# A change to a kernel

A Trainium2 kernel in raw Bass. Each change is traced through the code before it is run; then its result is given, and at the end why.

## The inputs

From the reference program:

~~~python
D_MODEL = 1024
BATCH = 1
SEQ = 512
DEPTH = 1
CHUNK = 64
Q_BLOCK = 128
EPS = 1e-6
SB_HEADS = 8
SB_HEAD_DIM = 64
SB_WIDTH = SB_HEADS * SB_HEAD_DIM
MLA_HEADS = 8
MLA_NOPE_DIM = 64
MLA_ROPE_DIM = 32
MLA_V_DIM = 64
MLA_Q_LORA = 384
MLA_KV_LORA = 256
MLA_QK_DIM = MLA_NOPE_DIM + MLA_ROPE_DIM
MLA_WIDTH = MLA_HEADS * MLA_V_DIM
ROPE_THETA = 10000.0
N_BRANCH = 2
IN_SPLIT_SIZES = (SB_WIDTH, SB_WIDTH, SB_WIDTH, SB_WIDTH,
                  MLA_Q_LORA, MLA_KV_LORA, MLA_ROPE_DIM, MLA_WIDTH,
                  N_BRANCH * D_MODEL)
IN_COLS = sum(IN_SPLIT_SIZES)
DEPTH_2 = 2
N_MIXERS = 2
N_HEADS = 16
HEAD_DIM = D_MODEL // N_HEADS
CONV_WIDTH = 3
D_FF = 4 * D_MODEL
PLE_DIM = 256
N_ATTN = (DEPTH_2 + 1) // 2
N_CONV = DEPTH_2 // 2
RMS_EPS = 1e-6
NEG_INF = -1e30
_drawn_inputs = setup_inputs
def setup_inputs(seed=0):
    out = dict(first_inputs(seed))
    for name, value in second_inputs(seed + 1).items():
        if name != "x":
            out[name + "_2"] = value
    return out
def setup_inputs(seed=0):
    import zlib
    import numpy as np
    out = dict(_drawn_inputs(seed))
    spreads = {}
    factors = {'norm_in_g': 8.0, 'b_gate': 5.283, 'q_norm_g': 8.0, 'kv_norm_g': 8.0, 'norm_f_g': 4.138}
    for name, (base, spread) in spreads.items():
        noise = np.random.default_rng([zlib.crc32(name.encode()), seed]).standard_normal(out[name].shape)
        drawn = base * np.exp(spread * noise) if base else spread * noise
        out[name] = __import__('jax').numpy.asarray(drawn.astype(out[name].dtype))
    for name, factor in factors.items():
        out[name] = (out[name] * factor).astype(out[name].dtype)
    return out
~~~

## The kernel

This version passes the check below. Parts that the changes do not touch are left out, as marked.

~~~python
from contextlib import ExitStack
import concourse.bass as bass
import numpy as np
from concourse import mybir
F32 = mybir.dt.float32
F32R = mybir.dt.float32r
ALU = mybir.AluOpType
ACT = mybir.ActivationFunctionType
AX = mybir.AxisListType.X
P = 128
S = 512
D = 1024
KT = D // P
TT = S // P
HD = 64
SB_HEADS = MLA_HEADS = 8
FOX_HEADS = 16
QK = 96
# ... lines 19 to 26 left out
UNIT = 2048
# ... lines 28 to 38 left out
    cols, width = const_offsets()
# ... lines 40 to 80 left out
        self.first = {}
        self.tile = []
        self.end = []
# ... lines 84 to 100 left out
class Place:
    def __init__(self, tab, name, j, i=0, per=0, passes=1, ahead=0):
        assert per % 2 == 0
        self.tab, self.i, self.per, self.passes = tab, i, per, passes
        self.at = tab.first[name] + j + ahead
        self.slot = self.at % 2
        self.exists = self.at < tab.count
        self.u = self.at + per * i
    @property
    def filler(self):
        return isinstance(self.u, int) and self.tab.filler[self.u]
    @property
    def split_cols(self):
        return slice(UNIT // 2, UNIT) if self.filler else slice(0, UNIT)
    @property
    def raw_cols(self):
        return slice(0, UNIT // 2) if self.filler else slice(0, UNIT)
    def column(self, column, v):
        step = 0
        if self.passes > 1 and self.per:
            step = column[v + self.per] - column[v]
            assert all(column[v + self.per * n] == column[v] + step * n for n in range(self.passes))
        return column[v] + step * self.i
    @property
    def landed(self):
        return self.column(self.tab.landed, self.at)
    @property
    def tile(self):
        return self.column(self.tab.tile, self.at)
    @property
    def bank(self):
        assert self.passes == 1 or not self.per or (self.tab.tile[self.at + self.per] - self.tab.tile[self.at]) % 4 == 0
        return self.tab.tile[self.at] % 4
    @property
    def freed(self):
        if self.at < 2:
            return None
        return self.tab.end[self.at - 2] if self.passes == 1 else self.column(self.tab.tile, self.at - 1)
    @property
    def half_freed(self):
        return self.tab.end[self.at - (4 if self.tab.filler[self.at - 2] else 2)]
# ... lines 142 to 149 left out
def hybrid_block_kernel(nc, ins, out):
    tab = UnitTable()
    ccols, cwidth = const_offsets()
    ctx = ExitStack()
    with ctx:
        def sb(name, shape, dt=F32):
# ... lines 156 to 160 left out
        act_a = sb("act_a", [P, 2, KT, S], F32R)
        act_b = sb("act_b", [P, 2, KT, S], F32R)
# ... lines 163 to 174 left out
        tmp = sb("tmp", [P, 4, S])
# ... lines 176 to 186 left out
        banks = [ctx.enter_context(nc.psum_tensor(f"bank{i}", [P, S], F32)) for i in range(8)]
# ... lines 188 to 197 left out
        def wt(i):
            return work[:, bass.ds(i * S, S)]
# ... lines 200 to 211 left out
        tile_done = sem("tile_done")
        tile_read = sem("tile_read")
# ... lines 214 to 227 left out
        silu_done = sem("silu_done")
        gate_out = sem("gate_out")
# ... lines 230 to 239 left out
        pad_zero = sem("pad_zero")
# ... lines 241 to 246 left out
        rope_spread = sem("rope_spread")
# ... lines 248 to 260 left out
        ATT = {}
        for kind in ("sb", "mla", "fox"):
            ATT[kind] = {n: sem(f"{kind}_{n}") for n in (
# ... lines 264 to 275 left out
        STARTS_FREE = {"sb": ("summed", "out", "gathered"),
                       "mla": ("scores", "out", "gathered"),
                       "fox": ("scores", "out", "gathered")}
        HI_STEPS = {"sb": (3, 5), "mla": (3, 3), "fox": (4, 6)}
        def qk_main(a):
# ... lines 281 to 287 stand in the diff
        PE_LAST = ("z0 z1 z2 t0 z3 t1 z4 t2 z5 t3 z6 g0 t4 v0 z7 g1 t5 t6 g2 t7 v1",
                   "z0 z1 z2 t0 z3 g3 t1 z4 t2 z5 g4 t3 z6 t4 v0 z7 g5 t5 t6 g6 t7 v1")
        ACT_LAST = ("e0 e1 s1 e2 p0 e3 w0 o0 p1 e4 o1 p2 e5 o2 p3 e6 s2 p4 e7 p5 o3 p6 p7",
# ... lines 291 to 297 stand in the diff
        Y_SB, Y_GATE0, Y_GATE1 = 0, 16, 8
        LATENTS = (28, 29, 30, 31, 8)
        BESIDE = {"sb": "gate0", "mla": "gate1", "fox": "fox_qk_next"}
        BESIDE_PASSES = {"mla": MLA_HEADS // 4, "fox": FOX_HEADS // 4 - 1}
# ... lines 302 to 310 left out
        def head_values(kind, i, hh):
            width = (FOX_HEADS if kind == "fox" else SB_HEADS) * HD
            v = work[:, TILES[kind]["v"] * S:TILES[kind]["v"] * S + TT * width].rearrange("p (a n) -> p a n", a=TT)
            return v[:, :, bass.ds(2 * HD * i + hh * HD, HD)]
# ... lines 315 to 322 stand in the diff
        HALVED = {"mlp0": (0, 1), "ple_gate0": (0, 1), "conv_in": (1,), "mlp1": (0, 1), "ple_gate1": (0, 1)}
        POOL_ADDS = range(1, 4)
        NORM_ORDER = "m0 a0 m1 m2 l0 m3 l1 m4 l2 a4 l3 w0 m5 a5 l4 m6 a6 l5 m7 a7 l6 l7 w1"
# ... lines 326 to 330 left out
        def stick_hi(act, A, h, r, offset):
# ... lines 332 to 337 left out
            nc.scalar.activation(act_b[:, 0, kt, valid(kt)], tmp[:, kt, valid(kt)], ACT.Copy).then_inc(A["part_hi"], 1)
        @block.sync
        def _(sp):
            def load(pl, dst, src, first=True):
# ... lines 342 to 344 left out
                sp.dma_start(dst, src).then_inc(raw_landed[pl.slot], 16)
# ... lines 346 to 370 left out
            sp.dma_start(wf_raw[:, :].rearrange("p (k n) -> p k n", k=KT),
                         attn_in[:, :, 3 * D:3 * D + FOX_HEADS]).then_inc(late_landed, 16)
# ... lines 373 to 389 left out
            o_sb = by_k(ins["w_o_sb"][0])
# ... lines 391 to 398 left out
                sp.wait_ge(tile_read, tab.end[tab.first["o_sb"] + 1])
# ... lines 400 to 403 left out
            for j in range(2):
                pl = Place(tab, "q_up", j)
                for h in range(4):
                    src = q_up[:, :, QK * (4 * j + h):QK * (4 * j + h + 1)]
# ... lines 408 to 414 left out
            kv_up = ins["w_kv_up"][0].rearrange("(k p) n -> p k n", p=P)
# ... lines 416 to 419 left out
            o_mla = by_k(ins["w_o_mla"][0])
# ... lines 421 to 441 left out
            def embed_gate(layer):
                gate = by_k(ins["w_ple_gate_2"][layer])
# ... lines 444 to 474 left out
            def conv_source(i, j):
                part, half = j % 3, j // 3
# ... lines 477 to 484 left out
            for a in range(TT):
                for half in range(2) if a == TT - 1 else (slice(None),):
                    cols = half if a < TT - 1 else slice(half * D // 2, (half + 1) * D // 2)
                    sp.wait_ge(out_tile, 2 * a + (2 if a < TT - 1 else half + 1))
                    sp.dma_start(out[0, a * P:(a + 1) * P, cols], token_major(OUT_X)[:, a, cols]).then_inc(out_saved, 16)
            sp.wait_ge(out_saved, 16 * (TT + 1))
        @block.tensor
        def _(pe):
            n = Steps()
            def weights(pl, hl, a, b):
                return wsp[:, pl.slot, hl, a:b]
            def bank(pl, m):
                return banks[(pl.bank + m) % 4]
            def empty(tile, m=0):
                if not isinstance(tile, int) or tile + m >= 4:
                    pe.wait_ge(tile_read, tile + m - 3)
            def three(dst, w, a, first, last, done=None):
                nc.tensor.matmul(dst, w[0], a[0], start=first, stop=False)
                nc.tensor.matmul(dst, w[0], a[1], start=False, stop=False)
                mm = nc.tensor.matmul(dst, w[1], a[0], start=False, stop=last)
                if done is not None:
                    mm.then_inc(done, 1)
            def unit(pl, k_tiles, width, m_tiles, x, ready=None, by_tile=False, start=0, whole=None, first_m=0, late=None):
                pe.wait_ge(w_split, pl.u + 1)
                end = whole or k_tiles
                order = [(k, m) for k in range(start, k_tiles) for m in range(first_m, m_tiles)]
                if by_tile:
                    order.sort(key=lambda km: km[1])
                for k, m in order:
                    if late and (k, m) == order[-2]:
                        late()
                    if ready and m == 0:
                        pe.wait_ge(ready[0], ready[1] + k + 1)
                    if k == 0:
                        empty(pl.tile, m)
                    c = k * width + m * P
                    three(bank(pl, m)[:, :], [weights(pl, hl, c, c + P) for hl in (0, 1)],
                          [x(hl, k) for hl in (0, 1)], k == 0, k == end - 1, tile_done if k == end - 1 else None)
            def first_units(name, ready, j=0):
# ... lines 524 to 526 left out
                for part, (pl, half) in enumerate(((a, 0), (b, 0), (a, 1), (b, 1))):
                    if part in halved:
                        pe.wait_ge(half_split, halves - len(halved) + (1 if pl is b else 2))
                    elif not half or part - 2 in halved:
                        pe.wait_ge(w_split, pl.u + 1)
# ... lines 532 to 540 stand in the diff
                            c = k * 256 + m * P
                            three(bank(pl, m)[:, :], [weights(pl, hl, c, c + P) for hl in (0, 1)],
                                  [from_a(hl, k) for hl in (0, 1)], k == 0, k == KT - 1,
                                  tile_done if k == KT - 1 else None)
            def beside(pl, share, read=None, ready=None):
# ... lines 546 to 548 left out
                if ready:
                    pe.wait_ge(ready, share + 1)
                for m in range(2):
                    c = share * 256 + m * P
# ... lines 553 to 564 stand in the diff
                return act_a[:, hl, k, :]
# ... lines 566 to 572 stand in the diff
                        unit(Place(tab, name, j, i, 2, passes), KT, 256, 2, x, ready if j == 0 else None, by_tile=j == 1)
# ... lines 574 to 577 left out
            def statistics(tiles):
                sum_over_features(tiles, tiles).then_inc(stat_done, 1)
                n.add("stat")
# ... lines 581 to 604 left out
            for r, rows in ((0, 120), (1, 37)):
                nc.tensor.transpose(banks[tile % 4][:, 0:rows], vec_raw[0:rows, r, :], ident[0:rows, 0:rows])\
                    .then_inc(tile_done, 1)
                tile += 1
            pe.wait_ge(x_landed, 16)
            for k in range(KT):
# ... lines 611 to 614 left out
                tr.then_inc(tile_done, 1)
# ... lines 616 to 619 left out
            for j in range(2):
                pl = Place(tab, "sb_v", j)
                unit_tokens(pl, KT, from_a, 256, lambda hl, k: weights(pl, hl, k * 256, (k + 1) * 256))
# ... lines 623 to 628 stand in the diff
                for hh in range(2):
# ... lines 630 to 636 stand in the diff
                              [qk(hl)[0:HD, c:S] for hl in (0, 1)], True, last, done)
# ... lines 638 to 673 left out
            pe.wait_ge(A["o_ready"], SB_HEADS // 2)
            statistics(3)
            unit(Place(tab, "o_sb", 0), 4, 512, 4, upper_b, by_tile=True)
            statistics(2)
            unit(Place(tab, "o_sb", 1), 4, 512, 4, upper_b, by_tile=True)
            for j in range(2):
                unit(Place(tab, "q_up", j), 3, 512, 4, from_b, (c_ready, 0) if j == 0 else None, by_tile=True)
            pl = Place(tab, "kv_up", 0)
            pe.wait_ge(w_split, pl.u + 1)
# ... lines 683 to 703 stand in the diff
                    dst = banks[s % 3][:, 0:cols]
# ... lines 705 to 729 left out
                def two_pairs(i, orders=(PE_ORDER, PE_ORDER)):
                    for a in range(2):
                        for what, s in steps(orders[a]):
                            if what != "g":
                                {"z": scores, "t": turn, "v": values}[what](2 * i + a, s)
                            elif orders is PE_LAST:
                                beside(Place(tab, "fox_out", 0), s, tab.extra["fox_out"], A["o_ready"])
                            else:
                                beside(Place(tab, BESIDE[kind], a, i, 2, passes), s)
                passes = BESIDE_PASSES[kind]
# ... lines 740 to 750 stand in the diff
            first_units("fox_qk", n["in"])
            n.add("in", KT)
            tile = tab.extra["fox_v"]
            empty(tile)
            for k in range(KT):
# ... lines 756 to 765 stand in the diff
                tile = tab.extra[name]
                pe.wait_ge(p_landed, 16 * (layer + 1))
                for k in range(2):
# ... lines 769 to 771 left out
                        tr = nc.tensor.transpose(banks[tile % 4][:, a * P:(a + 1) * P], work[:, c:c + P], ident)
# ... lines 773 to 779 stand in the diff
                    project_normed(name, x, ready)
# ... lines 781 to 793 left out
            def mlp(layer):
# ... lines 795 to 798 left out
                def chunk(i, first=False, last=False):
                    if first:
                        first_units(name, base)
                    for j in range(2 if first else 0, 8):
# ... lines 803 to 805 left out
                        else:
                            unit(pl, KT, 256, 2, from_b, (hid_ready, hid + KT * i) if j == 4 else None,
                                 by_tile=last and j == 7, late=begin_statistics if last and j == 7 else None)
# ... lines 809 to 875 left out
        def _(act):
            n = Steps()
            def table(name):
                nc.scalar.preload_act_table_set(name)
            def split(pl):
# ... lines 881 to 883 left out
                if pl.freed is not None:
                    act.wait_ge(tile_done, pl.freed)
                nc.scalar.activation(wsp[:, pl.slot, 0, pl.split_cols], raw[:, pl.slot, pl.raw_cols], ACT.Copy)\
                    .then_inc(w_hi, 1)
            def split_half(name, j, half):
                pl = Place(tab, name, j)
                cols = slice(half * UNIT // 2, (half + 1) * UNIT // 2)
                act.wait_ge(raw_landed[pl.slot], pl.landed)
                act.wait_ge(tile_done, pl.freed if half else pl.half_freed)
                nc.scalar.activation(wsp[:, pl.slot, 0, cols], raw[:, pl.slot, cols], ACT.Copy)\
                    .then_inc(w_hi if half else half_hi, 1)
            def ahead(name, j, i=0, per=0, passes=1):
                split(Place(tab, name, j, i, per, passes, ahead=1))
            def square(src, k, parity):
                if not isinstance(k, int) or k >= 2:
                    act.wait_ge(sq_added, n["added"] + k - 1)
                nc.scalar.activation(sq[:, parity, :], src, ACT.Square).then_inc(sq_done, 1)
# ... lines 901 to 903 left out
            def norm_input(gain, order, following=None, meanwhile=None):
                base, x0 = n["in"], n["x"]
                for what, k in steps(order):
                    if what == "h":
                        if order is FIRST_ORDER:
                            act.wait_ge(tile_read, 2 + k + 1)
                        else:
                            act.wait_ge(x_ready, x0 + k + 1)
# ... lines 912 to 931 left out
            def squares_of(name, tiles_at, following=None, split_before=0):
                for j in range(4):
# ... lines 934 to 936 left out
                    for m in range(2):
                        if j == 3 and m == 1 and following:
                            split_half(following, 1, 0)
                        act.wait_ge(tile_read, pl.tile + m + 1)
# ... lines 941 to 950 stand in the diff
            norm_input(G_IN, FIRST_ORDER, following="sb_qk")
            ahead("sb_qk", 1)
            make_rstd(rstd[:, :], D)
            for j in range(2, 4):
# ... lines 955 to 973 stand in the diff
                q, k = (head_rows(kind, which, i, hh) for which in "qk")
                scale = SCALE[kind]
                if moved(kind, hh):
                    at = sum(HI_STEPS[kind]) * i + HI_STEPS[kind][0]
                    act.wait_ge(A["staged"], 3 * (2 * i + 1))
                    nc.scalar.activation(moved_rows("q"), q, ACT.Copy, scale=scale).then_inc(A["stage_hi"], 1)
                    nc.scalar.activation(moved_rows("k"), k, ACT.Copy).then_inc(A["stage_hi"], 1)
                    act.wait_ge(A["stage_hi"], at + 2)
                    q, k, scale = moved_rows("q"), moved_rows("k"), 1.0
                nc.scalar.activation(qk(0)[0:rows, :], q, ACT.Copy, scale=scale).then_inc(A["stage_hi"], 1)
                nc.scalar.activation(qk(2)[0:rows, :], k, ACT.Copy).then_inc(A["stage_hi"], 1)
                if not first:
                    act.wait_ge(A["out"], FREE + 2 * i + hh - 1)
                if kind == "fox":
# ... lines 988 to 995 stand in the diff
                    for r, kt in enumerate(reversed(range(TT))):
# ... lines 997 to 1009 left out
                    for r, kt in enumerate(reversed(range(TT))):
                        act.wait_ge(A["summed"], FREE + 4 * h + r + 1)
                        nc.scalar.activation(tmp[:, kt, valid(kt)], banks[kt][:, valid(kt)], ACT.Exp).then_inc(A["w_exp"], 1)
# ... lines 1013 to 1019 stand in the diff
            def output_hi(kind, k):
                act.wait_ge(ATT[kind]["gathered"], FREE + 2 * k + 2)
                nc.scalar.activation(out_parts(kind, 0, k), output_tile(kind, k), ACT.Copy).then_inc(ATT[kind]["o_hi"], 1)
# ... lines 1023 to 1026 left out
            for k in range(5):
                act.wait_ge(tile_read, latents + k + 1)
# ... lines 1029 to 1034 stand in the diff
                nc.scalar.activation(dst, wt(LATENTS[k]), ACT.Copy).then_inc(c_hi, 1)
            table("sigmoid_and_others")
            for k in range(4):
                nc.scalar.activation(wt(Y_GATE0 + k), wt(Y_GATE0 + k), ACT.Sigmoid, bias=col(G_BGATE + k))\
# ... lines 1039 to 1045 stand in the diff
            for m in range(4):
                nc.scalar.activation(wt(11 + m), wt(TILES["mla"]["gate"] + m), ACT.Sigmoid).then_inc(gate_out, 1)
# ... lines 1048 to 1052 left out
            for j in range(2):
                ahead("q_up", j)
# ... lines 1055 to 1068 stand in the diff
                    j = s % TT
                    act.wait_ge(A["negmax"], 8 * i + s + 1)
                    nc.scalar.activation(tmp[:, s % 4, 0:(j + 1) * P], banks[s % 3][:, 0:(j + 1) * P], ACT.Exp,
                                         bias=negmax[:, s:s + 1], accum_out=rowsum[:, s:s + 1]).then_inc(A["exp"], 1)
                def turned_hi(i, s):
# ... lines 1074 to 1077 left out
                    src = banks[3 + s % 2][:, 0:(j + 1) * P].rearrange("p (b n) -> p b n", b=j + 1)
                    nc.scalar.activation(act_b[:, 0, 0:j + 1, j * P:(j + 1) * P], src, ACT.Copy).then_inc(A["pt_hi"], 1)
                def two_pairs(i, orders=(ACT_ORDER, ACT_ORDER), last=False):
                    for a in range(2):
                        pair = 2 * i + a
                        for what, s in steps(orders[a]):
                            if what == "s":
                                if not (last and a == 1 and s == 2):
                                    stage(kind, pair + s // 2, s % 2)
                            elif what == "w" and orders is ACT_LAST:
                                ahead("fox_out", 0)
                            elif what == "w":
                                ahead(BESIDE[kind], a, i, 2, passes)
                            elif what == "o":
                                output_hi(kind, s)
# ... lines 1093 to 1106 stand in the diff
            for k in range(KT):
                nc.scalar.activation(wt(Y_GATE1 + k), wt(Y_GATE1 + k), ACT.Sigmoid, bias=col(G_BGATE + KT + k))\
                    .then_inc(branch_gate, 1)
            ahead("o_mla", 1)
            for k in range(KT):
                act.wait_ge(gate_merge, k + 1)
                nc.scalar.activation(act_a[:, 0, k, :], wt(Y_SB + k), ACT.Copy).then_inc(merged_hi, 1)
# ... lines 1114 to 1122 left out
            act.wait_ge(forget_log, 1)
# ... lines 1124 to 1130 stand in the diff
                pl = Place(tab, name, 0)
                for m in (m0, m0 + 1):
                    act.wait_ge(tile_done, pl.tile + m + 1)
                    nc.scalar.activation(wt(4 * j + m), banks[(pl.bank + m) % 4][:, :], ACT.Copy).then_inc(tile_read, 1)
# ... lines 1135 to 1262 left out
        def _(dve):
# ... lines 1264 to 1268 left out
            def split(pl):
# ... lines 1270 to 1272 left out
                cols = pl.split_cols
                V.tensor_tensor(wsp[:, pl.slot, 1, cols], raw[:, pl.slot, pl.raw_cols], wsp[:, pl.slot, 0, cols].bitcast(F32),
                                ALU.subtract).then_inc(w_split, 1)
            def split_half(name, j, half):
                pl = Place(tab, name, j)
                cols = slice(half * UNIT // 2, (half + 1) * UNIT // 2)
# ... lines 1279 to 1281 left out
            def ahead(name, j, i=0, per=0, passes=1):
                split(Place(tab, name, j, i, per, passes, ahead=1))
# ... lines 1284 to 1289 left out
            def scaled(dst, pl, m=0):
                V.tensor_tensor(dst, done(pl, m)[:, :], rstd[:, :], ALU.mult).then_inc(tile_read, 1)
# ... lines 1292 to 1334 left out
            def values_out(name, j, at, width, i=0, per=0, passes=1):
                pl = Place(tab, name, j, i, per, passes)
                ahead(name, j, i, per, passes)
                for a in range(TT):
                    c = at * S + a * width + 256 * j
                    V.tensor_scalar(work[:, bass.ds(c + 256 * per * i, 256)], done(pl, a)[:, 0:256],
                                    rstd_tok[:, a:a + 1], None, ALU.mult).then_inc(tile_read, 1)
# ... lines 1342 to 1347 left out
            for mark, (kind, what) in enumerate(marks):
                V.memset(free_mark[:, mark:mark + 1], 0.0).then_inc(ATT[kind][what], FREE)
            tile = tab.extra["sb_qk"]
            for at, width in ((0, 120), (120, 37)):
                dve.wait_ge(tile_done, tile + 1)
                V.tensor_copy(gains[:, at:at + width], banks[tile % 4][:, 0:width]).then_inc(tile_read, 1)
                tile += 1
            for k in range(KT):
                dve.wait_ge(tile_done, tile + 1)
# ... lines 1357 to 1365 left out
            for dst, src in ((identr[:, :], ident), (trir[:, :], rest["tri"]), (negonesr[:, :], rest["negones"]),
                             (maskr[:, 0, :], rest["foxmask"]), (maskr[:, 1, :], rest["mlamask"]),
                             (maskr[:, 2, :], rest["sbmask"])):
                V.tensor_copy(dst, src).then_inc(const_split, 1)
# ... lines 1370 to 1384 left out
            for j in range(2):
                values_out("sb_v", j, TILES["sb"]["v"], SB_HEADS * HD)
# ... lines 1387 to 1402 stand in the diff
                q, k = (head_rows(kind, which, i, hh) for which in "qk")
                scale = SCALE[kind]
                if moved(kind, hh):
                    q, k, scale = moved_rows("q"), moved_rows("k"), None
                dve.wait_ge(A["stage_hi"], end - before_v - 1)
                low(qk(1)[0:rows, :], q, qk(0)[0:rows, :], A["staged"], scale)
                dve.wait_ge(A["stage_hi"], end - before_v)
# ... lines 1410 to 1420 stand in the diff
                rows = slice(hh * HD, (hh + 1) * HD)
                src, dst = banks[4 + hh if kind == "sb" else 5][0:HD, :], output_tile(kind, i)[rows, :]
                if kind == "fox":
                    V.tensor_scalar(dst, src, 1.0, None, ALU.mult).then_inc(A["gathered"], 1)
                else:
                    V.tensor_tensor(dst, src, wt(TILES[kind]["gate"] + i)[rows, :], ALU.mult).then_inc(A["gathered"], 1)
            def output_lo(kind, k):
                dve.wait_ge(ATT[kind]["o_hi"], k + 1)
# ... lines 1429 to 1437 stand in the diff
                    def part_lo(r, offset):
# ... lines 1439 to 1469 left out
                    pl = Place(tab, BESIDE["sb"], hh, i, 2, SB_HEADS // 2)
# ... lines 1471 to 1477 stand in the diff
            for k in range(SB_HEADS // 2):
# ... lines 1479 to 1515 left out
            for j in range(2):
# ... lines 1517 to 1519 left out
                for m in range(4):
                    dst = wt(TILES["mla"]["q"] + 4 * j + m)
                    bank, part = done(pl, m), tmp[64:96, m % 2, :]
                    V.tensor_tensor(dst[0:96, :], bank[0:96, :], rope[0:96, :], ALU.mult).then_inc(dve_step, 1)
                    if 4 * j + m > 1:
                        dve.wait_ge(q_rotated, 4 * j + m - 1)
                    V.tensor_tensor(part, bank[96:128, :], rope[96:128, :], ALU.mult).then_inc(tile_read, 1)
                    dve.wait_ge(dve_step, n.add("step"))
                    dve.wait_ge(tile_read, pl.tile + m + 1)
                    V.tensor_tensor(dst[64:96, :], dst[64:96, :], part, ALU.add).then_inc(q_rotated, 1)
            def softmax_attention(kind, heads):
# ... lines 1531 to 1540 left out
                def turned_lo(i, s):
                    j = s % TT
                    dve.wait_ge(A["pt_hi"], 8 * i + s + 1)
                    src = banks[3 + s % 2][:, 0:(j + 1) * P].rearrange("p (b n) -> p b n", b=j + 1)
# ... lines 1545 to 1550 left out
                def two_pairs(i, orders=(DVE_ORDER, DVE_ORDER), last=False):
                    for a in range(2):
                        pair = 2 * i + a
                        for what, s in steps(orders[a]):
                            if what == "s":
                                if not (last and a == 1 and s == 2):
                                    stage(kind, pair + s // 2, s % 2)
                            elif what == "g":
                                gather(kind, pair, s)
                            elif what == "x":
                                unit_out(i, a, s)
                            elif what == "o":
                                output_lo(kind, s)
# ... lines 1564 to 1579 stand in the diff
                low(act_a[:, 1, k, :], wt(Y_SB + k), act_a[:, 0, k, :], merged)
# ... lines 1581 to 1601 left out
            dve.wait_ge(tile_read, tab.end[tab.first["w_out"] + 3])
# ... lines 1603 to 1617 left out
            tile = tab.extra["fox_v"]
            f, t, total = (tmp[0:FOX_HEADS, a, :] for a in range(3))
            dve.wait_ge(tile_done, tile + 1)
            V.tensor_tensor(f, banks[tile % 4][0:FOX_HEADS, :], rstd[0:FOX_HEADS, :], ALU.mult).then_inc(tile_read, 1)
# ... lines 1622 to 1630 left out
            hi = decay_row[0:FOX_HEADS, 0, :].bitcast(F32)
# ... lines 1632 to 1642 stand in the diff
                for k in range(2):
                    dve.wait_ge(tile_done, tile + k + 1)
# ... lines 1645 to 1649 left out
                for j in range(4):
# ... lines 1651 to 1653 left out
                    for m in range(2):
                        if j == 3 and m == 1:
                            split_half(f"mlp{layer}", 1, 0)
                        if layer == 0 and j == 0:
                            dve.wait_ge(tile_done, pl.tile + m + 1)
                            src = banks[6 + m]
                        else:
                            src = done(pl, m)
                        V.tensor_copy(wt(8 + 2 * j + m), src[:, :]).then_inc(tile_read, 1)
# ... lines 1663 to 1746 left out
            for j in range(12):
# ... lines 1748 to 1753 left out
                part, pair = j % 3, j // 3
# ... lines 1755 to 1887 left out
~~~

## The check

Each version is built for the chip and then run in the instruction-level simulator with its race detector on. The run must end, and the outputs must be finite and agree with the reference within bounds. A version can fail by a data race, a semaphore race, a deadlock, NaN or inf, wrong values, a read of memory that it has not written, or a refusal by the build. The simulator fills memory that was never written with NaN and refuses most reads of bytes that still belong to an earlier tile.

## Change 1, to the kernel above

~~~diff
--- before.py
+++ after.py
@@ -281,7 +281,8 @@
             return head_qk[:, a, :]
         def qk_spare(a):
             return act_b[:, a // 2, 4 + a % 2, :]
-        QK_PARTS = (qk_main, qk_spare)
+        def qk_parts(kind, hh):
+            return (qk_main, qk_spare)[hh ^ (kind == "mla")]
         PE_ORDER = "z0 z1 z2 g0 t0 z3 g1 t1 z4 g2 t2 z5 g3 t3 z6 g4 t4 v0 z7 g5 t5 t6 g6 t7 g7 v1"
         ACT_ORDER = "e0 s1 e1 e2 p0 e3 p1 e4 p2 e5 p3 e6 s2 p4 e7 p5 w0 p6 p7"
         DVE_ORDER = "m0 m1 n0 s1 m2 n1 p0 m3 n2 p1 m4 n3 p2 m5 n4 p3 m6 n5 n6 m7 p4 g0 n7 p5 s2 p6 p7 x0 x1 g1"
@@ -291,7 +292,9 @@
                     "e0 e1 s1 e2 p0 e3 p1 o4 e4 p2 e5 o5 p3 e6 p4 o6 e7 p5 p6 p7")
         DVE_LAST = ("m0 m1 n0 n1 m2 s1 m3 p0 n2 o0 p1 m4 n3 m5 o1 p2 n4 p3 n5 o2 m6 n6 m7 p4 g0 n7 p5 s2 o3 p6 p7 g1",
                     "m0 m1 n0 n1 m2 s1 m3 p0 n2 p1 o4 m4 n3 m5 p2 n4 o5 p3 n5 m6 n6 m7 p4 g0 o6 n7 p5 p6 p7 g1")
-        EARLY_OUT = 7
+        ACT_MLA_LAST = "e0 s1 e1 e2 p0 e3 p1 e4 p2 e5 p3 e6 p4 e7 p5 w0 o0 o1 p6 p7 o2"
+        DVE_MLA_LAST = "m0 m1 n0 s1 m2 n1 p0 m3 n2 p1 m4 n3 p2 m5 n4 p3 m6 n5 n6 m7 p4 g0 n7 p5 o0 p6 o1 p7 x0 x1 o2 g1"
+        EARLY_OUT = {"mla": 3, "fox": 7}
         def steps(order):
             return [(w[0], int(w[1:])) for w in order.split()]
         TILES = {"sb": dict(q=0, k=4, v=8, gate=12), "mla": dict(q=8, k=16, v=28, gate=24), "fox": dict(q=0, k=8, v=16)}
@@ -315,8 +318,9 @@
         decay_parts = ssum[0:48, :]
         def output_tile(kind, i):
             return wt(TILES[kind]["k"] + 2 * i if kind == "mla" else TILES[kind]["q"] + i)
+        UPPER = (6, 7, 4, 5)
         def out_parts(kind, hl, k):
-            return act_a[:, hl, k, :] if kind == "fox" else act_b[:, hl, 4 + k, :]
+            return act_a[:, hl, k, :] if kind == "fox" else act_b[:, hl, UPPER[k], :]
         FIRST_ORDER = "h0 h1 h2 u0 h3 h4 u1 h5 h6 h7 q0 q1 q2 q3 q4 q5 q6 q7"
         FOX_ORDER = "h0 u1 h1 h2 q0 h3 q1 h4 q2 h5 q3 h6 q4 h7 q5 q6 q7"
         HI_ORDER = "h0 h1 e0 h2 h3 w0 q0 q1 h4 w1 h5 q2 q3 h6 q4 h7 q5 q6 q7"
@@ -532,9 +536,9 @@
                     if not half:
                         for m in range(2):
                             empty(pl.tile, m)
-                    if part == 3:
-                        statistics(KT)
                     for k in range(half * KT // 2, (half + 1) * KT // 2):
+                        if part == 3 and k == KT // 2 + 1:
+                            statistics(KT)
                         if pl is a:
                             pe.wait_ge(in_ready, ready + k + 1)
                         for m in range(2):
@@ -553,12 +557,12 @@
                     three(banks[6 + m][:, :], [weights(pl, hl, c, c + P) for hl in (0, 1)],
                           [from_a(hl, share) for hl in (0, 1)], share == 0, share == KT - 1,
                           tile_done if share == KT - 1 else None)
-            def unit_tokens(pl, k_tiles, x, cols, rhs, skip=0):
+            def unit_tokens(pl, k_tiles, x, cols, rhs):
                 pe.wait_ge(w_split, pl.u + 1)
                 for a in range(TT):
-                    empty(pl.tile, skip + a)
+                    empty(pl.tile, a)
                     for k in range(k_tiles):
-                        three(bank(pl, skip + a)[:, 0:cols], [x(hl, k)[:, a * P:(a + 1) * P] for hl in (0, 1)],
+                        three(bank(pl, a)[:, 0:cols], [x(hl, k)[:, a * P:(a + 1) * P] for hl in (0, 1)],
                               [rhs(hl, k) for hl in (0, 1)], k == 0, k == k_tiles - 1,
                               tile_done if k == k_tiles - 1 else None)
             def from_a(hl, k):
@@ -566,7 +570,7 @@
             def from_b(hl, k):
                 return act_b[:, hl, k, :]
             def upper_b(hl, k):
-                return act_b[:, hl, 4 + k, :]
+                return act_b[:, hl, UPPER[k], :]
             def project(name, passes, x, ready=None, first=0):
                 with pe.Fori(first, passes) as i:
                     for j in range(2):
@@ -623,6 +627,7 @@
             for j in range(2):
                 unit(Place(tab, "sb_gate", j), KT, 256, 2, from_a)
             A = ATT["sb"]
+            pe.wait_ge(tile_read, tab.end[tab.first["sb_gate"] + 1])
             pe.wait_ge(pad_zero, 1)
             pe.wait_ge(const_split, CONST_SPLITS)
             with pe.Fori(0, SB_HEADS // 2) as i:
@@ -630,7 +635,7 @@
                     h = 2 * i + hh
                     pl = Place(tab, BESIDE["sb"], hh, i, 2, SB_HEADS // 2)
                     pe.wait_ge(A["staged"], 3 * h + 3)
-                    qk = QK_PARTS[hh]
+                    qk = qk_parts("sb", hh)
                     def scores(kt, last, done=None):
                         c = min(kt * P, S - 2 * P)
                         three(banks[kt][:, c:S], [qk(2 + hl)[0:HD, kt * P:(kt + 1) * P] for hl in (0, 1)],
@@ -683,21 +688,21 @@
             pe.wait_ge(c_ready, 5)
             def kv_latents(hl, k):
                 return head_qk[:, 2 * hl + k, :]
+            def v_cols(hl, k):
+                return weights(pl, hl, k * 1024, (k + 1) * 1024).rearrange("p (h c) -> p h c", h=8)[:, :, HD:P]
+            unit_tokens(pl, 2, kv_latents, S, v_cols)
             for h in range(MLA_HEADS):
-                empty(pl.tile, h)
+                empty(pl.tile, TT + h)
                 for k in range(2):
                     c = k * 1024 + h * P
-                    three(bank(pl, h)[0:HD, :], [weights(pl, hl, c, c + HD) for hl in (0, 1)],
+                    three(bank(pl, TT + h)[0:HD, :], [weights(pl, hl, c, c + HD) for hl in (0, 1)],
                           [kv_latents(hl, k) for hl in (0, 1)], k == 0, k == 1, tile_done if k == 1 else None)
-            def v_cols(hl, k):
-                return weights(pl, hl, k * 1024, (k + 1) * 1024).rearrange("p (h c) -> p h c", h=8)[:, :, HD:P]
-            unit_tokens(pl, 2, kv_latents, S, v_cols, skip=MLA_HEADS)
             def softmax_attention(kind, heads, width):
                 A = ATT[kind]
                 mask = maskr[:, MASK[kind], :]
                 def scores(i, s):
                     hh, j = divmod(s, TT)
-                    qk = QK_PARTS[hh]
+                    qk = qk_parts(kind, hh)
                     if j == 0:
                         pe.wait_ge(A["staged"], 3 * (2 * i + hh) + 3)
                     cols = max((j + 1) * P, 2 * P)
@@ -740,11 +745,11 @@
                 with pe.Fori(0, heads // 4 - 1) as i:
                     two_pairs(i)
                 two_pairs(heads // 4 - 1, *([PE_LAST] if kind == "fox" else []))
+            pe.wait_ge(tile_read, tab.end[tab.first["kv_up"]])
             pe.wait_ge(pad_zero, 2)
             softmax_attention("mla", MLA_HEADS, QK)
-            pe.wait_ge(ATT["mla"]["o_ready"], MLA_HEADS // 2)
             for j in range(2):
-                unit(Place(tab, "o_mla", j), 4, 512, 4, upper_b, by_tile=j == 1)
+                unit(Place(tab, "o_mla", j), 4, 512, 4, upper_b, (ATT["mla"]["o_ready"], 0) if j == 0 else None, by_tile=j == 1)
             project_normed("w_out", from_a, (merged, 0))
             end_statistics()
             n.add("in", KT)
@@ -756,10 +761,10 @@
                 three(banks[tile % 4][0:FOX_HEADS, :], [wf[:, hl, k, :] for hl in (0, 1)],
                       [from_a(hl, k) for hl in (0, 1)], k == 0, k == KT - 1, tile_done if k == KT - 1 else None)
             turn_rstd()
-            with pe.Fori(0, 2) as i:
-                for j in range(2):
-                    pl = Place(tab, "fox_v", j, i, 2, 2)
-                    unit_tokens(pl, KT, from_a, 256, lambda hl, k: weights(pl, hl, k * 256, (k + 1) * 256))
+            for j in range(4):
+                pl = Place(tab, "fox_v", j)
+                unit_tokens(pl, KT, from_a, 256, lambda hl, k: weights(pl, hl, k * 256, (k + 1) * 256))
+            pe.wait_ge(tile_read, tab.end[tab.first["fox_v"] + 3])
             pe.wait_ge(pad_zero, 3)
             softmax_attention("fox", FOX_HEADS, HD)
             def mixer_out(name, layer, x, ready):
@@ -773,7 +778,7 @@
                     tr.then_inc(tile_done, 1)
                     tile += 1
                 if layer == 0:
-                    for share in range(EARLY_OUT, KT):
+                    for share in range(EARLY_OUT["fox"], KT):
                         beside(Place(tab, name, 0), share, ready=ready[0])
                     project_normed(name, x, first=1)
                 else:
@@ -941,10 +946,6 @@
                         k = 2 * j + m
                         square(wt(tiles_at + k), k, (n["squares"] + k) % 2)
                 squared(KT, last=True)
-            def splits(name, passes, per=2):
-                with act.Fori(0, passes) as i:
-                    for j in range(per):
-                        ahead(name, j, i, per, passes)
             table("natural_log_exp_and_others")
             act.wait_ge(prologue_ready, 1)
             act.wait_ge(tile_read, 2)
@@ -955,19 +956,9 @@
                 ahead("sb_qk", j)
             for j in range(2):
                 ahead("sb_v", j)
-            table("sigmoid_and_others")
-            for j in range(2):
-                ahead("sb_gate", j)
-                pl = Place(tab, "sb_gate", j)
-                for m in range(2):
-                    act.wait_ge(tile_read, pl.tile + m + 1)
-                    if j:
-                        act.wait_ge(silu_done, m + 1)
-                    nc.scalar.activation(tmp[:, m, :], wt(TILES["sb"]["gate"] + 2 * j + m), ACT.Sigmoid).then_inc(gate_out, 1)
-            table("natural_log_exp_and_others")
             def stage(kind, i, hh, first=False):
                 A = ATT[kind]
-                qk = QK_PARTS[hh]
+                qk = qk_parts(kind, hh)
                 rows = QK if kind == "mla" else HD
                 if not first:
                     act.wait_ge(A["summed" if kind == "sb" else "scores"], FREE + TT * (2 * i + hh - 1))
@@ -988,8 +979,20 @@
                     pick = consts[0:48, bass.ds(ccols["sel"].start + 2 * i + hh, 1)]
                     nc.scalar.activation(decay_row[:, hh, :], decay_parts, ACT.Copy, scale=pick).then_inc(A["stage_hi"], 1)
                 nc.scalar.activation(head_v[:, hh, 0, :, :], head_values(kind, i, hh), ACT.Copy).then_inc(A["stage_hi"], 1)
+            table("sigmoid_and_others")
+            for j in range(2):
+                ahead("sb_gate", j)
+                if j == 0:
+                    act.wait_ge(tile_read, tab.end[tab.first["sb_v"] + 1])
+                    stage("sb", 0, 0, first=True)
+                pl = Place(tab, "sb_gate", j)
+                for m in range(2):
+                    act.wait_ge(tile_read, pl.tile + m + 1)
+                    if j:
+                        act.wait_ge(silu_done, m + 1)
+                    nc.scalar.activation(tmp[:, m, :], wt(TILES["sb"]["gate"] + 2 * j + m), ACT.Sigmoid).then_inc(gate_out, 1)
+            table("natural_log_exp_and_others")
             A = ATT["sb"]
-            act.wait_ge(tile_read, tab.end[tab.first["sb_v"] + 1])
             def stick_pair(i, last=False):
                 for hh in range(2):
                     h = 2 * i + hh
@@ -1013,7 +1016,6 @@
                         if r:
                             stick_hi(act, A, h, r - 1, TT)
                     stick_hi(act, A, h, TT - 1, TT)
-            stage("sb", 0, 0, first=True)
             with act.Fori(0, SB_HEADS // 2 - 1) as i:
                 stick_pair(i)
             stick_pair(SB_HEADS // 2 - 1, last=True)
@@ -1029,6 +1031,7 @@
                 square(wt(LATENTS[k]), k, (n["squares"] + k) % 2)
             squared(5)
             make_rstd(wt(9), Q_LORA)
+            ahead("o_sb", 0)
             def latent_hi(k):
                 act.wait_ge(c_normed, k + 1)
                 dst = act_b[:, 0, k, :] if k < 3 else head_qk[:, k - 3, :]
@@ -1039,7 +1042,6 @@
                     .then_inc(branch_gate, 1)
             for k in range(3):
                 latent_hi(k)
-            ahead("o_sb", 0)
             for k in range(4, KT):
                 nc.scalar.activation(wt(Y_GATE0 + k), wt(Y_GATE0 + k), ACT.Sigmoid, bias=col(G_BGATE + k))\
                     .then_inc(branch_gate, 1)
@@ -1055,14 +1057,18 @@
             ahead("kv_up", 0)
             pl = Place(tab, "kv_up", 0)
             act.wait_ge(tile_read, pl.tile)
-            for h in range(MLA_HEADS + TT):
-                act.wait_ge(tile_done, pl.tile + h + 1)
-                bank = banks[(pl.bank + h) % 4]
-                if h < MLA_HEADS:
-                    dst, src = wt(TILES["mla"]["k"] + h)[0:HD, :], bank[0:HD, :]
+            for m in range(TT + MLA_HEADS):
+                act.wait_ge(tile_done, pl.tile + m + 1)
+                bank = banks[(pl.bank + m) % 4]
+                if m < TT:
+                    dst, src = wt(TILES["mla"]["v"] + m), bank[:, :]
                 else:
-                    dst, src = wt(TILES["mla"]["v"] + h - MLA_HEADS), bank[:, :]
+                    dst, src = wt(TILES["mla"]["k"] + m - TT)[0:HD, :], bank[0:HD, :]
                 nc.scalar.activation(dst, src, ACT.Copy).then_inc(tile_read, 1)
+                if m == TT + 1:
+                    act.wait_ge(tile_read, pl.tile + TT + 1)
+                    act.wait_ge(rope_spread, 16 * MLA_HEADS)
+                    stage("mla", 0, 0, first=True)
             def softmax_attention(kind, heads):
                 A = ATT[kind]
                 def exponentials(i, s):
@@ -1093,14 +1099,12 @@
                             else:
                                 {"e": exponentials, "p": turned_hi}[what](pair, s)
                 passes = BESIDE_PASSES[kind]
-                stage(kind, 0, 0, first=True)
                 with act.Fori(0, heads // 4 - 1) as i:
                     two_pairs(i)
-                two_pairs(heads // 4 - 1, *([ACT_LAST] if kind == "fox" else []), last=True)
-                for k in range(EARLY_OUT if kind == "fox" else 0, heads // 2):
+                two_pairs(heads // 4 - 1, ACT_LAST if kind == "fox" else (ACT_ORDER, ACT_MLA_LAST), last=True)
+                for k in range(EARLY_OUT[kind], heads // 2):
                     output_hi(kind, k)
             act.wait_ge(tile_read, tab.end[tab.first["kv_up"]])
-            act.wait_ge(rope_spread, 16 * MLA_HEADS)
             softmax_attention("mla", MLA_HEADS)
             ahead("o_mla", 0)
             table("sigmoid_and_others")
@@ -1124,7 +1128,11 @@
             nc.scalar.activation(f, f, ACT.Ln, bias=1.0).then_inc(forget_log, 1)
             act.wait_ge(decay_done, 2)
             nc.scalar.activation(decay_row[0:FOX_HEADS, 0, :], tmp[0:FOX_HEADS, 2, :], ACT.Copy).then_inc(forget_log, 1)
-            splits("fox_v", 2)
+            for j in range(4):
+                ahead("fox_v", j)
+                if j == 2:
+                    act.wait_ge(tile_read, tab.end[tab.first["fox_v"]])
+                    stage("fox", 0, 0, first=True)
             act.wait_ge(tile_read, tab.end[tab.first["fox_v"] + 3])
             softmax_attention("fox", FOX_HEADS)
             def embed_out(name, j, m0):
@@ -1387,16 +1395,9 @@
             def silu(at, sigmoid):
                 dve.wait_ge(gate_out, n.add("gate"))
                 V.tensor_tensor(wt(at), wt(at), sigmoid, ALU.mult).then_inc(silu_done, 1)
-            for j in range(2):
-                pl = Place(tab, "sb_gate", j)
-                ahead("sb_gate", j)
-                for m in range(2):
-                    scaled(wt(TILES["sb"]["gate"] + 2 * j + m), pl, m)
-                for m in range(2):
-                    silu(TILES["sb"]["gate"] + 2 * j + m, tmp[:, m, :])
             def stage(kind, i, hh):
                 A = ATT[kind]
-                qk = QK_PARTS[hh]
+                qk = qk_parts(kind, hh)
                 rows = QK if kind == "mla" else HD
                 end = sum(HI_STEPS[kind]) * i + sum(HI_STEPS[kind][0:hh + 1])
                 before_v = 2 if kind == "fox" else 1
@@ -1410,11 +1411,22 @@
                 low(qk(3)[0:rows, :], k, qk(2)[0:rows, :], A["staged"])
                 dve.wait_ge(A["stage_hi"], end)
                 low(head_v[:, hh, 1, :, :], head_values(kind, i, hh), head_v[:, hh, 0, :, :], A["staged"])
+            def clear_padding():
+                V.memset(act_b[:, 0:2, TT - 1, 2 * P:3 * P].bitcast(F32), 0.0).then_inc(pad_zero, 1)
+            for j in range(2):
+                pl = Place(tab, "sb_gate", j)
+                ahead("sb_gate", j)
+                if j == 0:
+                    clear_padding()
+                    dve.wait_ge(tile_read, tab.end[tab.first["sb_v"] + 1])
+                    stage("sb", 0, 0)
+                for m in range(2):
+                    scaled(wt(TILES["sb"]["gate"] + 2 * j + m), pl, m)
+                for m in range(2):
+                    silu(TILES["sb"]["gate"] + 2 * j + m, tmp[:, m, :])
             def beside_out(dst, pl, m):
                 dve.wait_ge(tile_done, pl.tile + m + 1)
                 V.tensor_tensor(dst, banks[6 + m][:, :], rstd[:, :], ALU.mult).then_inc(tile_read, 1)
-            def clear_padding():
-                V.memset(act_b[:, 0:2, TT - 1, 2 * P:3 * P].bitcast(F32), 0.0).then_inc(pad_zero, 1)
             def gather(kind, i, hh):
                 A = ATT[kind]
                 dve.wait_ge(A["out"], FREE + 2 * i + hh + 1)
@@ -1429,9 +1441,7 @@
                 low(out_parts(kind, 1, k), output_tile(kind, k), out_parts(kind, 0, k), ATT[kind]["o_ready"])
             A = ATT["sb"]
             dve.wait_ge(stash_saved, 16)
-            clear_padding()
             dve.wait_ge(silu_done, 4)
-            dve.wait_ge(tile_read, tab.end[tab.first["sb_v"] + 1])
             def stick_pair(i, last=False):
                 for hh in range(2):
                     h = 2 * i + hh
@@ -1471,7 +1481,6 @@
                     for m in range(2):
                         beside_out(wt(16 + 4 * i + 2 * hh + m), pl, m)
                     gather("sb", i, hh)
-            stage("sb", 0, 0)
             with dve.Fori(0, SB_HEADS // 2 - 1) as i:
                 stick_pair(i)
             stick_pair(SB_HEADS // 2 - 1, last=True)
@@ -1564,16 +1573,17 @@
                             else:
                                 {"m": maxima, "n": normalize, "p": turned_lo}[what](pair, s)
                 passes = BESIDE_PASSES[kind]
-                stage(kind, 0, 0)
                 with dve.Fori(0, heads // 4 - 1) as i:
                     two_pairs(i)
-                two_pairs(heads // 4 - 1, *([DVE_LAST] if kind == "fox" else []), last=True)
-                for k in range(EARLY_OUT if kind == "fox" else 0, heads // 2):
+                two_pairs(heads // 4 - 1, DVE_LAST if kind == "fox" else (DVE_ORDER, DVE_MLA_LAST), last=True)
+                for k in range(EARLY_OUT[kind], heads // 2):
                     output_lo(kind, k)
                 dve.wait_ge(w_split, tab.first[BESIDE[kind]] + 2 * passes + (2 if kind == "fox" else 1))
+            clear_padding()
             dve.wait_ge(rope_spread, 16 * MLA_HEADS)
+            dve.wait_ge(tile_read, Place(tab, "kv_up", 0).tile + TT + 1)
+            stage("mla", 0, 0)
             dve.wait_ge(tile_read, tab.end[tab.first["kv_up"]])
-            clear_padding()
             softmax_attention("mla", MLA_HEADS)
             def merged_lo(k):
                 dve.wait_ge(merged_hi, k + 1)
@@ -1632,11 +1642,13 @@
             V.tensor_copy(decay_parts[0:FOX_HEADS, :], hi).then_inc(dve_step, 1)
             n.add("step")
             chain(V.tensor_tensor(decay_parts[32:32 + FOX_HEADS, :], total, hi, ALU.subtract))
-            with dve.Fori(0, 2) as i:
-                for j in range(2):
-                    values_out("fox_v", j, 16, FOX_HEADS * HD, i, 2, 2)
+            clear_padding()
+            for j in range(4):
+                values_out("fox_v", j, 16, FOX_HEADS * HD)
+                if j == 2:
+                    dve.wait_ge(tile_read, tab.end[tab.first["fox_v"]])
+                    stage("fox", 0, 0)
             dve.wait_ge(tile_read, tab.end[tab.first["fox_v"] + 3])
-            clear_padding()
             softmax_attention("fox", FOX_HEADS)
             def mixer_end(name, layer):
                 tile = tab.extra[name]
~~~

### Trace

1. Hunks in order.
 - `qk_parts(kind, hh)` swaps head_qk and act_b slots 4 and 5 for mla.
 - ACT_MLA_LAST, DVE_MLA_LAST and EARLY_OUT mla=3 move three mla output splits into the last pair.
 - `UPPER = (6, 7, 4, 5)` renumbers the act_b output slots.
 - `first_units`: `statistics(KT)` moves to k=5 of part 3.
 - `unit_tokens` loses `skip`; kv_up computes V first, then keys.
 - PE gains waits on tile_read before the three attentions; o_mla waits o_ready per k.
 - fox_v loops unroll on PE, ACT and DVE.
 - The first stage of each attention, and each `clear_padding`, move earlier. `ahead("o_sb", 0)` moves earlier on ACT.

2. qk_parts. `hh ^ (kind == "mla")` gives index 1, 0 for mla and 0, 1 otherwise. Is head_qk overwritten while kv_up reads its latents there? The early mla head 0 now writes act_b[:, 0:2, 4:6], not head_qk. Head 1 writes head_qk at `s1`, after `e0`, which waits negmax 1; that follows PE's z0. The skill's TensorE page says MATMULs complete in program order, so the kv_up reads are over. Closed.

3. UPPER. The writer `out_parts` and reader `upper_b` use the same table. In the last mla pair, o0 and o1 write slots 6 and 7, and o2 writes slot 4. Slot 4 held head 6's q and k. o2 stands after e7 and p7 in ACT_MLA_LAST, so head 6's scores are finished. k=3 writes slot 5 after the loop. Closed.

4. Last-pair order. ACT's o2 waits gathered FREE+6, meaning heads 0 to 5; pair 2's `g1` on DVE precedes pair 3. DVE o0 waits o_hi 1; ACT reaches o0 after p5 and w0, needing nothing DVE does later. DVE o1 follows p6; ACT issues o0 and o1 before p6. DVE o2 follows p7, x0 and x1, and ACT's o2 needs only p7. No cycle.

5. o_mla unit 0 now starts at o_ready 1. Could it write bank 3 while p6 reads `banks[3 + s % 2]`, s=6? PE must first pass v1, whose operand is the transposed probabilities of s=4..7, so p6 and p7 precede it. Banks 0 to 2 were read by e5 to e7 and m5 to m7 earlier. Bank 5, read by g1, is not used. Each k waits `o_ready` ≥ k+1, raised in order. Closed to the extent that the hidden `values` waits for its operand.

6. Statistics. Part 3 is (b, half 1), k=4..7; the call comes at k=5, between groups of matmuls. The weight wait already stood before the old call, so no new wait precedes ACT's squares. Closed.

7. kv_up. There are still 12 tiles: m=0..3 V into wt(28..31), m=4..11 keys into wt(16..23). PE waits c_ready 5 before any of them, so latents 28 to 31 are consumed. The ACT stage after m=5 waits tile_read ≥ tile+5, covering four V tiles and head 0's key; rope_spread 128 covers the rope rows. q tile 0: the last q_up tile waits q_rotated ≥ 6 before its tile_read, so tile 0 is final. `pe.wait_ge(tile_read, tab.end[...kv_up])` protects the banks. Where SP issues the rope spread is not printed.

8. fox. Stage 0,0 at j=2 waits tile_read end[fox_v unit 0]; heads 0 to 3 lie in that unit. decay_parts is written by DVE before values_out j=0, hence before that count. ACT `ahead("fox_v", 2)` waits unit 1's tile_done, no cycle. Offsets 256*j cover 0..768 as the old 256*j+512*i did. PE waits end[fox_v+3] and pad_zero 3. Closed.

9. `ahead("o_sb", 0)` now runs before the latent copies on ACT. It splits o_sb unit 1, waiting raw_landed and a tile_done two units earlier; ACT has already read five latent tiles. No later ACT product is visible in its waits.

10. sb padding. `clear_padding()` used to follow `dve.wait_ge(stash_saved, 16)` and now precedes it. The stash's source is not printed. `beside_out` writes wt(16..31) after that wait, which could be its purpose. Left open, no fault claimed.

11. sb early stage. ACT and DVE both wait sb_v's end, then stage into head_qk and head_v. DVE then does `scaled` for sb_gate, which ACT awaits. No cycle. PE waits tile_read end[sb_gate+1] for the banks.

12. What did the old place of the stage order besides the banks? Old chain: DVE `silu_done` ≥ 4, then stage, then staged 3, then PE scores, then ACT's first head. Therefore ACT touched tmp in the attention only after all four silus had read `tmp[:, m, :]`.

13. New chain: staged 3 comes before gate unit 0 is even scaled. pad_zero 1 is earlier too. tile_read end[sb_gate+1] is raised by `scaled`, which stands before `silu` in the j=1 trip. So PE may finish head 0's scores with silu 3 and 4 still pending on tmp[:, 0] and tmp[:, 1].

14. Does ACT wait for silu 3 and 4 itself? Its only lines are `if j: act.wait_ge(silu_done, m + 1)`, values 1 and 2, which cover the j=0 silus. It then enters `stick_pair(0)`. The DVE `silu_done` 4 wait now orders only DVE's attention work.

15. Does ACT write tmp[:, 0:2] before anything from DVE's attention work? The printed Exp into `tmp[:, kt, valid(kt)]` waits summed, which needs DVE's `part_lo`; that write is ordered. The first loop (kt=3, 2, 1, 0) is left out, but `stick_hi` serves both offsets and copies from `tmp[:, kt, valid(kt)]`, so tmp holds first-phase values before any sum. If ACT writes these from the scores, the kt=1 and kt=0 writes have no printed order after DVE's silu 3 and 4 reads. For head 0, a reuse wait against an earlier head would have nothing to wait for. In time a table load separates them, but time is not an order, and the engines run independently.

16. Weighing. mla, fox, the output slots and the counts close on printed lines. The riskiest place is tmp at the start of sb attention: the ordering through staged was lost, and the replacement wait on tile_read covers banks only. Next come the unprinted stash source and rope spread. The forecast is a race between ACT's first sb writes to tmp and DVE's last silu reads, with the hidden first loop leaving real room for a pass.

Verdict before the run: it fails with a data race (chance of passing: 46 in 100).

### Result

The version passed the check.

## Why change 1 passed

A near version failed with a data race:

~~~text
PsumBankConflict: PSUM bank conflict (core 0): PE WRITE(bank3) and the earlier DVE READ(bank3) both use PSUM bank 3, partitions 0-31, and nothing orders them: the earlier instruction is DVE instruction #66 and engine PE is only synchronized with DVE instructions through #64.
Prior Instruction I-10714 : DVE TensorTensor wait:S[tile_done]>=28 out=[dt.float32@work_set+6656:[[16384, 128], [1, 512]]] in=[dt.float32@bank3_set:[[512, 128], [1, 512]], dt.float32@rstd_set:[[512, 128], [1, 512]]] op=AluOpType.mult  update:S[tile_read]++1
[cut]
~~~

From that version to this one:

~~~diff
--- before.py
+++ after.py
@@ -628,4 +628,5 @@
                 unit(Place(tab, "sb_gate", j), KT, 256, 2, from_a)
             A = ATT["sb"]
+            pe.wait_ge(tile_read, tab.end[tab.first["sb_gate"] + 1])
             pe.wait_ge(pad_zero, 1)
             pe.wait_ge(const_split, CONST_SPLITS)
~~~

The riskiest move puts `stage("sb", 0, 0)` on DVE ahead of the `scaled` reads of the sb_gate tiles. Before, those reads preceded the stage, so PE's `pe.wait_ge(A["staged"], 3 * h + 3)` also ordered the first `scores` writes after them. Now `staged` reaches 3 before unit 0 is scaled and orders none of them.

PE's own `empty` does not fill the gap. The message's DVE read waits `tile_done` ≥ 28 and writes offset 6656 = 13 × 512, which is `wt(13)`: sb_gate j=0, m=1, tile 27, bank 3. The j=1 tiles are 28 and 29, and their `empty` waits ask only for `tile_read` 25 and 26.

The added `pe.wait_ge(tile_read, tab.end[tab.first["sb_gate"] + 1])` asks for all four gate reads, so bank 3 is read before PE writes it again. Without it the run reported PE ordered with DVE only through #64 while the read is #66; #64 is likely the stage's last `low`. The rule comes from the message and from the skill's PSUM page: two engines on one bank and quadrant must be ordered. On a chip the near version was not run; that page gives `PSUM_COLLISION` and wrong reads if the accesses overlap.

The trace in hindsight. Step 15 went wrong. It quoted `tmp[:, kt, valid(kt)]` in `stick_hi`, a read, and supposed an earlier ACT write with no order after the last two silus. The only printed ACT write to `tmp` inside sb attention is the `Exp`, which waits `A["summed"]`; steps 14 and 15 had themselves ordered it behind DVE's `silu_done` 4 wait and `part_lo`. No printed pair supported the race, and the run's detector found none.

Step 11 had the deciding line but closed it without numbers: tile 27 against `empty` waits of 25 and 26.

Other corrections. Step 3: slot 4 holds only the high parts of q and k; the low parts are in slot 5. Step 6: at k=5 the groups are open, since `stop` comes at k = 7, so `statistics(KT)` is inside them, not between groups. Step 10's stash question showed no fault in the run.

To carry over. When a stage is moved ahead of the PSUM reads that its semaphore used to follow, compare the last tile read with what the next PE writer still waits for. Name a race only when both accesses are printed.
